# A change to a kernel

A Trainium2 kernel in Tile. Each change is traced through the code before it is run; then its result is given, and at the end why.

## The inputs

From the reference program:

~~~python
D_MODEL = 1024
BATCH = 1
SEQ = 2048
DEPTH = 1
D_MIX = D_MODEL
GLA_HEADS = 4
GLA_VW = D_MIX // 2
GLA_KW = GLA_VW // 2
GLA_DV = GLA_VW // GLA_HEADS
GLA_DK = GLA_KW // GLA_HEADS
GLA_GATE_RANK = 16
GLA_GATE_NORM = 16.0
GLA_CHUNK = 64
RWKV_VW = D_MIX - GLA_VW
RWKV_HEAD = 64
RWKV_HEADS = RWKV_VW // RWKV_HEAD
DECAY_LORA = 64
AAA_LORA = 64
GATE_LORA = 128
MV_LORA = 32
GN_EPS = 64e-5
D_FF = 128 * ((8 * D_MODEL // 3 + 127) // 128)
CONV_W = 3
NORM_EPS = 1e-6
N_MOD = 6
GLA_COLS = 2 * GLA_KW + 2 * GLA_VW + GLA_GATE_RANK
RWKV_COLS = 3 * RWKV_VW + DECAY_LORA + AAA_LORA + GATE_LORA
IN_COLS = GLA_COLS + RWKV_COLS
kernel_name = 'hybrid_gla_rwkv7_convffn_adaln'
_first_inputs = setup_inputs
_narrow_inputs = setup_inputs
~~~

The reference program's inputs, by name, type and shape:

~~~text
x: float32 [1, 2048, 1024]
c: float32 [1, 1024]
ada_w: float32 [1, 1024, 6144]
ada_b: float32 [1, 6144]
norm_mix_g: float32 [1, 1024]
w_in: float32 [1, 1024, 3344]
w_in_vres: float32 [0, 1024, 32]
gla_gk_up: float32 [1, 16, 256]
gla_gk_b: float32 [1, 256]
gla_norm_g: float32 [1, 128]
rwkv_mu: float32 [1, 1792]
rwkv_mu_vres: float32 [0, 32]
w_lora_up: float32 [1, 64, 512]
w0: float32 [1, 512]
a_lora_up: float32 [1, 64, 512]
a0: float32 [1, 512]
g_lora_up: float32 [1, 128, 512]
v_lora_up: float32 [0, 32, 512]
v0: float32 [0, 512]
k_k: float32 [1, 512]
k_a: float32 [1, 512]
r_k: float32 [1, 8, 64]
gn_g: float32 [1, 512]
gn_b: float32 [1, 512]
w_out: float32 [1, 1024, 1024]
norm_ffn_g: float32 [1, 1024]
ffn_up: float32 [1, 1024, 5632]
ffn_conv_w: float32 [1, 3, 5632]
ffn_conv_b: float32 [1, 5632]
ffn_down: float32 [1, 2816, 1024]
final_g: float32 [1024]
~~~

## The kernel

This version passes the check below. Parts that the changes do not touch are left out, as marked.

~~~python
from contextlib import ExitStack
import numpy as np
import concourse.bass as bass
import concourse.tile as tile
from concourse import mybir
from concourse._compat import with_exitstack
F32 = mybir.dt.float32
F32R = mybir.dt.float32r
BF16 = mybir.dt.bfloat16
U32 = mybir.dt.uint32
AF = mybir.ActivationFunctionType
ALU = mybir.AluOpType
P = 128
D = 1024
KT = 8
NB = 512
CQ = 128
NC_ = 2
NH = 22
# ... lines 20 to 34 left out
    def put(name, a):
        o, w = _CL[name]
        a = np.asarray(a, np.float32).reshape(a.shape[0], -1)
        assert a.shape[1] == w
        c[:a.shape[0], o:o + w] = a
    i = np.arange(P)
    j64 = np.arange(64)
    same = (i[:, None] // 64) == (i[None, :] // 64)
# ... lines 43 to 69 left out
_VL = {}
# ... lines 71 to 78 left out
def hybrid_kernel(ctx, tc, x, cst, vec, c_row, ada_t, w_in, w_v, w_first, w_z, gk_up, wa_up, g_up,
                  w_out, ffn_up, ffn_down, out, T=2048):
    nc = tc.nc
    NBLK = T // NB
    V = nc.vector
    A = nc.scalar
    G = nc.gpsimd
    PE = nc.tensor
    const = ctx.enter_context(tc.tile_pool(name="const", bufs=1))
    dram = ctx.enter_context(tc.tile_pool(name="dram", bufs=1, space=bass.MemoryType.DRAM))
    ph1 = ExitStack()
    psum_s = ctx.enter_context(tc.tile_pool(name="psum_s", bufs=2, space=bass.MemoryType.PSUM))
    pools = {"psum": ph1.enter_context(tc.tile_pool(name="psum1", bufs=2, space=bass.MemoryType.PSUM)), "g": 2}
    def transpose(out, in_):
        PE.transpose(out=out, in_=in_, identity=ident)
# ... lines 94 to 96 left out
    def bank(tag):
        own = tag in ("rs", "rj")
        return (psum_s if own else pools["psum"]).tile([P, 512], F32, name=tag + "_bank", tag=tag, bufs=1 if own else 2)
# ... lines 100 to 105 left out
    ident = const.tile([P, P], F32, name="ident")
# ... lines 107 to 112 left out
    x2d = [dram.tile([P, KT, NB], F32, name=f"x2_{b}") for b in range(NBLK)]
    mod = const.tile([P, 48], F32, name="mod")
    rn2 = const.tile([P, NBLK, 4], F32, name="rn2")
# ... lines 116 to 122 left out
    pools["w"] = ph1.enter_context(tc.tile_pool(name="wp1", bufs=2))
    pools["np"], pools["nst"], pools["nhl"], pools["nev"], pools["nx"] = 2, 4, 6, 3, 2
    pools["h"] = ph1.enter_context(tc.tile_pool(name="hp1", bufs=1))
# ... lines 126 to 129 left out
        def __init__(self, src, split=True, cols=1024, key=None, at=0, keep=True):
            n = pools["np"]
            step = 1024 // n
            self.step = step
            self.st, self.hi, self.lo = [], [], []
            for i in range((cols + step - 1) // step):
                w = min(step, cols - i * step)
                if split and (key, at + i) in kept:
                    pair = []
                    for s_, from_ in zip(("hi", "lo"), kept[key, at + i]):
                        t = pools["w"].tile([P, step], F32R, name="w_" + s_, tag="w" + s_, bufs=pools["nhl"])
                        nc.sync.dma_start(out=t.bitcast(F32), in_=from_)
                        pair.append(t)
                    self.hi.append(pair[0])
                    self.lo.append(pair[1])
                    continue
                t = pools["w"].tile([P, step], F32, name="w_st", tag="wst", bufs=pools["nst"])
                nc.sync.dma_start(out=t[:, 0:w], in_=src[:, i * step:i * step + w])
                self.st.append(t)
                if split:
                    hi = pools["w"].tile([P, step], F32R, name="w_hi", tag="whi", bufs=pools["nhl"])
                    lo = pools["w"].tile([P, step], F32R, name="w_lo", tag="wlo", bufs=pools["nhl"])
                    A.copy(out=hi[:, 0:w], in_=t[:, 0:w])
                    split_n[0] += 1
                    eng = G if split_n[0] % 3 == 0 else V
                    eng.tensor_tensor(out=lo[:, 0:w], in0=t[:, 0:w], in1=hi[:, 0:w].bitcast(F32), op=ALU.subtract)
                    self.hi.append(hi)
                    self.lo.append(lo)
                    if key is not None and keep:
                        to = []
                        for s_, t in (("hi", hi), ("lo", lo)):
                            d_ = dram.tile([P, step], F32, name=f"k{s_}_{len(kept)}")
                            (A if s_ == "hi" else nc.sync).dma_start(out=d_, in_=t.bitcast(F32))
                            to.append(d_)
                        kept[key, at + i] = to
# ... lines 165 to 174 left out
        ws = Weights(ada_t[ft], split=False).st
# ... lines 176 to 179 left out
        for ft in range(16, 48):
            ada_dot(ft)
            yield
        V.tensor_tensor(out=mod[:, 16:48], in0=acc2[:, 16:48], in1=acc2[:, 64:96], op=ALU.add)
        V.tensor_tensor(out=mod[:, 16:48], in0=mod[:, 16:48], in1=vcol("ada_b", 16, 32), op=ALU.add)
        V.scalar_tensor_tensor(out=mod[:, 32:40], in0=mod[:, 32:40], scalar=1.0, in1=vcol("norm_ffn_g", 0, 8), op0=ALU.add, op1=ALU.mult)
    def sum_tok(sums, ts=range(4)):
        ps = pools["norm"]()
# ... lines 188 to 190 left out
    def rstd_tok(r, ps, ts=range(4)):
        c = slice(ts[0], ts[-1] + 1)
        V.tensor_scalar(out=r[:, c], in0=ps[:, c], scalar1=1.0 / D, scalar2=EPS, op0=ALU.mult, op1=ALU.add)
        G.tensor_tensor(out=r[:, c], in0=r[:, c], in1=mhalf[:, c], op=ALU.pow)
    def spread(np_, r, ts=range(4)):
        ps = pools["norm"]()
        for t in ts:
            PE.matmul(out=ps[:, t * P:(t + 1) * P], lhsT=r[:, t:t + 1].broadcast_to([P, P]), rhs=ident, start=True, stop=True)
        rb = np_.tile([P, NB], F32, name="rbc", tag="ns", bufs=1)
        c = slice(ts[0] * P, (ts[-1] + 1) * P)
        A.copy(out=rb[:, c], in_=ps[:, c])
        return rb
    def add_square(np_, acc, src, first, eng):
        if first:
            A.activation(out=acc, in_=src, func=AF.Square)
        else:
            sq = (pools["sq"]() if "sq" in pools else np_.tile([P, NB], F32, name="x_sq", tag="sq", bufs=1))[:, 0:src.shape[1]]
            A.activation(out=sq, in_=src, func=AF.Square)
            eng.tensor_tensor(out=acc, in0=acc, in1=sq, op=ALU.add)
    def modulate(np_, src, rb, at, ks, h):
        for k in ks:
            hi, lo = hpair()
            h.append((hi, lo))
            xk = np_.tile([P, NB], F32, name="x_k", tag="xt", bufs=pools["nx"])
# ... lines 215 to 218 left out
    step = [0]
    def gemm3(ps, w, h):
        for k in range(KT):
            tc.cur_priority += step[0]
            wh, wl = w.pair(k * P, P)
            hi, lo = h[k]
# ... lines 225 to 231 left out
    V.tensor_scalar(out=omu, in0=vcol("mu", 0, 14), scalar1=-1.0, scalar2=1.0, op0=ALU.mult, op1=ALU.add)
# ... lines 233 to 236 left out
    def hpair():
        if "pair" in pools:
            return pools["pair"]()
        hi = pools["h"].tile([P, NB], F32R, name="h_hi", tag="hhi", bufs=pools["hb"])
        lo = pools["h"].tile([P, NB], F32R, name="h_lo", tag="hlo", bufs=pools["hb"])
# ... lines 242 to 244 left out
    def stats_a(b):
        src = lambda k: x[k, :, b * NB:(b + 1) * NB]
        acc = ap.tile([P, NB], F32, name="x_ss", tag="ns", bufs=1)
        for k in range(KT):
            xk = ap.tile([P, NB], F32, name="x_k", tag="xt", bufs=pools["nx"])
# ... lines 250 to 256 left out
    def stage_a(b, ks):
        src = lambda k: x[k, :, b * NB:(b + 1) * NB]
# ... lines 259 to 272 left out
    def values_tok(b, h, i):
        bks = [gbank(), gbank()]
        for c in range(2):
            w = Weights(w_v[i, c], key=("v", i, c), keep=b + 1 < NBLK)
            parts_ = [(k, t) for k in range(4) for t in range(4)] if c == 0 else [(k, t) for p_ in range(2) for k in range(4) for t in (2 * p_, 2 * p_ + 1)]
            for k, t in parts_:
                tc.cur_priority += step[0] // 4
                wh, wl = w.pair(k * 256, 256)
                hi, lo = (a_[:, t * P:(t + 1) * P] for a_ in h[4 * c + k])
# ... lines 282 to 287 left out
        for p_ in range(2):
# ... lines 289 to 339 left out
    def fill(n=0):
# ... lines 341 to 344 left out
        at = tc.cur_priority
        tc.cur_priority = at + lag[0]
        step[0] = 3 if n < 9 else 0
        for _ in range(n):
# ... lines 349 to 351 left out
        step[0] = 0
    def prep_d(b):
        h = []
        for k in range(KT):
            hi, lo = hpair()
            h.append((hi, lo))
            m = ap.tile([P, NB], F32, name="mx", tag=pools["mx"], bufs=pools["nev"])
            nc.sync.dma_start(out=m, in_=mixd[b][:, k, :])
            A.copy(out=hi, in_=m)
            V.tensor_tensor(out=lo, in0=m, in1=hi.bitcast(F32), op=ALU.subtract)
        return h
    def pair_gemm(wsrc, t0, name, h, keep):
        bks = [gbank(), gbank()]
        for c in range(2):
            ws = [Weights(wsrc[t][:, c * NB:(c + 1) * NB], cols=NB, key=(name, t), at=c, keep=keep) for t in (t0, t0 + 1)]
            for k in range(4):
                hi, lo = h[4 * c + k]
                for ps, w in zip(bks, ws):
                    wh, wl = w.pair(k * P, P)
# ... lines 371 to 374 left out
    def stage_d(b, h, acc=None, pair=False, before=None, after=None):
        if acc is None:
            acc = ap.tile([P, NB], F32, name="x_ss", tag="ns", bufs=1)
        bks = None
        for ft in range(KT):
            if pair and ft >= KT - 2:
                if bks is None:
                    if before is not None:
                        before()
                    bks = pair_gemm(w_out, ft, "out", h, True)
                ps = bks[ft - KT + 2]
                if ft == KT - 1:
                    bks = None
            elif pair and ft < 2:
                if ft == 0:
                    bks = pair_gemm(w_out, 0, "out", h, True)
                ps = bks[ft]
                if ft == 1:
                    bks = None
            else:
                ps = gbank()
                gemm3(ps, Weights(w_out[ft], key=("out", ft)), h)
            if ft == 0 and after is not None:
                after()
            xr = ap.tile([P, NB], F32, name="xr", tag="xt", bufs=pools["nx"])
            nc.sync.dma_start(out=xr, in_=x[ft, :, b * NB:(b + 1) * NB])
            V.scalar_tensor_tensor(out=xr, in0=ps, scalar=mod[:, 16 + ft:17 + ft], in1=xr, op0=ALU.mult, op1=ALU.add)
            add_square(ap, acc, xr, ft == 0, G)
            nc.sync.dma_start(out=x2d[b][:, ft, :], in_=xr)
            if ft < KT - 1:
                yield
        fin = lambda: rstd_tok(rn2[:, b], sum_tok(acc))
        if pair:
            return fin
        yield
        fin()
    cp = ph1.enter_context(tc.tile_pool(name="cp", bufs=1))
    cg = ph1.enter_context(tc.tile_pool(name="cg", bufs=1))
    late = ("rw_sv", "rw_uv", "rw_yq", "s_tmp", "hn_rkrj", "yf0", "yf1", "p1s", "g_up_sb", "rw_vc", "rw_pg", "rw_bv", "rw_ec",
            "rw_rbk", "rw_t", "rw_bkt", "rw_mab", "rw_y16", "rw_x32", "rw_z32")
    def ctile(shape, dt, name, tag=None, bufs=1):
        tag = tag or name
        early = tag.startswith("gl_") or tag in ("wlev", "gk_up_sb", "qz", "atf", "atd0", "atd1", "sc_row")
        return (cl if tag in late else cg if early else cp).tile(shape, dt, name=name, tag=tag, bufs=bufs)
    def cst1(shape, name, src=None, dt=F32):
# ... lines 420 to 423 left out
    slots = (("rw_bk", 1), ("rw_rbk", 2), ("rw_rbk", 2), ("gl_g", 1), ("gl_vt", 1))
# ... lines 425 to 429 left out
    scr = ctile([P, D], F32, name="sc_row")
# ... lines 431 to 442 left out
    A.activation(out=th, in_=scr, func=AF.Tanh, scale=0.5)
    V.scalar_tensor_tensor(out=scr, in0=th, scalar=1.0, in1=scr, op0=ALU.add, op1=ALU.mult)
    ss = ap.tile([P, NB], F32, name="x_ss", tag="ns", bufs=1)
# ... lines 446 to 456 left out
    rb = spread(ap, r0)
    b1 = const.tile([P, 8], F32, name="ada_b1")
    V.tensor_scalar(out=b1, in0=vcol("ada_b", 8, 8), scalar1=1.0, scalar2=None, op0=ALU.add)
    banks = [gbank(), gbank()] + [bank(t_) for t_ in ("gl", "gl", "rp", "rp", "rs", "rj")]
    h0 = []
    for k in range(KT):
        for ft in (8 + k, k):
# ... lines 464 to 466 left out
        V.tensor_scalar(out=mod[:, 8 + k:9 + k], in0=acc2[:, 8 + k:9 + k], scalar1=b1[:, k:k + 1], scalar2=vcol("norm_mix_g", k), op0=ALU.add, op1=ALU.mult)
        V.tensor_tensor(out=mod[:, k:k + 1], in0=acc2[:, k:k + 1], in1=vcol("ada_b", k), op=ALU.add)
        xk = x0[k]
        (V if k == 0 else G).tensor_tensor(out=xk, in0=xk, in1=rb, op=ALU.mult)
        hi, lo = hpair()
        A.activation(out=hi, in_=xk, func=AF.Identity, scale=mod[:, 8 + k:9 + k], bias=mod[:, k:k + 1])
        A.activation(out=xk, in_=xk, func=AF.Identity, scale=mod[:, 8 + k:9 + k], bias=mod[:, k:k + 1])
        V.tensor_tensor(out=lo, in0=xk, in1=hi.bitcast(F32), op=ALU.subtract)
        h0.append((hi, lo))
        w = Weights(w_first[k])
        for j in range(8):
            if j >= 4:
                wh, wl = w.pair(NB, NB)
# ... lines 480 to 484 left out
            wh, wl = w.pair(j * P, P)
# ... lines 486 to 501 left out
    g_up_sb = cst1([P, 512], "g_up_sb", g_up)
# ... lines 503 to 507 left out
        A.copy(out=wlev[:, i_ * 384:(i_ + 1) * 384], in_=wtmp)
    bones_r = cst1([P, P], "bones_r", dt=F32R)
    A.copy(out=bones_r, in_=cc("bones"))
    w0h = cst1([P, 4], "w0h")
    V.tensor_scalar(out=w0h, in0=vcol("w0", 0, 4), scalar1=0.5, scalar2=None, op0=ALU.mult)
    a0h = cst1([P, 4], "a0h")
    V.tensor_scalar(out=a0h, in0=vcol("a0", 0, 4), scalar1=0.5, scalar2=None, op0=ALU.mult)
    kah = cst1([P, 8], "kah")
    V.tensor_scalar(out=kah[:, 0:4], in0=vcol("k_a", 0, 4), scalar1=0.5, scalar2=None, op0=ALU.mult)
    V.tensor_scalar(out=kah[:, 4:8], in0=vcol("k_a", 0, 4), scalar1=-0.5, scalar2=1.0, op0=ALU.mult, op1=ALU.add)
    gng_h = cst1([P, 1], "gng_h")
    V.tensor_scalar(out=gng_h, in0=vcol("gla_norm_g"), scalar1=0.5, scalar2=None, op0=ALU.mult)
# ... lines 520 to 532 left out
    state = {}
    def gla(b, ch):
# ... lines 535 to 544 left out
        ps = bank("gl")
        PE.matmul(out=ps[:, 0:256], lhsT=z, rhs=gk_up_sb, start=True, stop=True)
        ga = ctile([P, 256], F32, name="gl_ga", tag="gl_ga")
        A.activation(out=ga, in_=ps[:, 0:256], func=AF.Abs)
        A.activation(out=ga, in_=ga, func=AF.Exp, scale=-1.0)
        A.activation(out=ga, in_=ga, func=AF.Ln, bias=1.0)
        V.scalar_tensor_tensor(out=ga, in0=ps[:, 0:256], scalar=0.0, in1=ga, op0=ALU.min, op1=ALU.subtract)
        gh = ctile([P, 2, 256], F32R, name="gl_gh", tag="gl_gh")
        A.copy(out=gh[:, 0], in_=ga)
        V.tensor_tensor(out=gh[:, 1], in0=ga, in1=gh[:, 0].bitcast(F32), op=ALU.subtract)
# ... lines 555 to 580 left out
        for f in range(2):
# ... lines 582 to 585 left out
            for par in range(2):
# ... lines 587 to 589 left out
                for hf in range(2):
                    a_ = hf * 64
                    PE.matmul(out=pv[a_:a_ + 32, 0, 32:64], lhsT=d[r, 2, a_:a_ + 32], rhs=d[r, 2, a_ + 32:a_ + 64], start=True, stop=True)
                for l in range(1, 7):
                    for hf in range(2):
                        hs = slice(hf * 64, hf * 64 + 64)
# ... lines 596 to 633 left out
        G.tensor_scalar(out=rn, in0=rn, scalar1=1.0 / 128.0, scalar2=EPS, op0=ALU.mult, op1=ALU.add)
        G.tensor_tensor(out=rn, in0=rn, in1=mhalf[:, 0:4], op=ALU.pow)
        V.tensor_tensor(out=osb, in0=opv, in1=rn.unsqueeze(2).broadcast_to([P, 4, P]), op=ALU.mult)
# ... lines 637 to 640 left out
        A.activation(out=osq, in_=gt, func=AF.Tanh, scale=0.5)
        V.scalar_tensor_tensor(out=osq, in0=osq, scalar=1.0, in1=gt, op0=ALU.add, op1=ALU.mult)
        V.scalar_tensor_tensor(out=osq, in0=xpv, scalar=gng_h[:, 0:1], in1=osq, op0=ALU.mult, op1=ALU.mult)
        nc.sync.dma_start(out=mixd[b][:, 0:4, cs], in_=osq)
    def qp(name, tag=None):
        return ctile([P, 4, CQ], F32, name=name, tag=tag or name, bufs=1)
    def head_norm(sq, tag, pre):
        ps = bank(tag)
# ... lines 649 to 654 left out
        G.tensor_tensor(out=rk, in0=rk, in1=mhalf, op=ALU.pow)
        rx = ctile([P, 8, 64], F32, name="hn_rx", tag="rw_e" if tag == "rp" else "s_tmp", bufs=1)
        A.copy(out=rx, in_=rk.unsqueeze(2).broadcast_to([P, 8, 64]))
# ... lines 658 to 663 left out
    def rwkv_p(b, q, n):
# ... lines 665 to 668 left out
        pg = ctile([P, CQ], F32, name="rw_pg", tag="rw_pg", bufs=2)
# ... lines 670 to 674 left out
        ps = bank("rp")
# ... lines 676 to 678 left out
        pv = ps.rearrange("p (x d) -> p x d", d=64)
        V.tensor_reduce(out=vm, in_=pv, axis=mybir.AxisListType.X, op=ALU.add)
        vc = ctile([P, 8, 64], F32, name="rw_vc", tag="rw_vc", bufs=2)
        V.scalar_tensor_tensor(out=vc, in0=vm.unsqueeze(2).broadcast_to([P, 8, 64]), scalar=-1.0 / 64.0, in1=pv, op0=ALU.mult, op1=ALU.add)
        lw, an, kp_ = qp("rw_lw"), qp("rw_an"), qp("rw_kp")
        A.activation(out=wa[0:64], in_=wa[0:64], func=AF.Tanh)
        psw, psa = bank("rp"), bank("rp")
        pw_ = psw.rearrange("p (j t) -> p j t", j=4)
        pv = psa.rearrange("p (j t) -> p j t", j=4)
# ... lines 688 to 692 left out
        G.tensor_scalar(out=lw, in0=lw, scalar1=-0.5 * DECAY, scalar2=-0.5 * DECAY, op0=ALU.mult, op1=ALU.add)
# ... lines 694 to 720 left out
        T_ = ctile([P, NC_, 4, 3, 64], F32, name="rw_t", tag="rw_t", bufs=2)
# ... lines 722 to 725 left out
        for par in range(2):
            r = slice(par * 64, par * 64 + 64)
            b0, k0 = (0, 64) if par == 0 else (64, 0)
# ... lines 729 to 735 left out
        for c in range(NC_):
# ... lines 737 to 741 left out
            for par in range(2):
                rb, rk_ = pars[par], pars[1 - par]
# ... lines 744 to 854 left out
    def rwkv_s(n):
        b, q = units[n]
        T_, rbk, yf, bkts, bv, pg, ec = (parts[n][k_] for k_ in ("T", "rbk", "yf", "bkts", "bv", "pg", "ec"))
# ... lines 858 to 861 left out
        for c in range(NC_):
# ... lines 863 to 868 left out
            for par in range(2):
                r = slice(par * 64, par * 64 + 64)
                A.copy(out=p1s[r, par], in_=pv[r, 0:4])
            ps = bank("rs")
# ... lines 873 to 876 left out
            for par in range(2):
                r = slice(par * 64, par * 64 + 64)
                A.copy(out=uv[r, par], in_=pv[r, 0:4])
            fill()
            ps = bank("rs")
# ... lines 882 to 886 left out
            for par in range(2):
                r = slice(par * 64, par * 64 + 64)
                V.tensor_tensor(out=svn[r, par], in0=pv[r, 0:4], in1=sv[r, par], op=ALU.add)
                V.tensor_tensor(out=svn[r, par], in0=svn[r, par], in1=ec[r, :, c:c + 1].broadcast_to([64, 4, 64]), op=ALU.mult)
            state["sv"] = svn
# ... lines 892 to 894 left out
            ps = bank("rs")
            pv = ps.rearrange("p (h d) -> p h d", h=8)
            for h in range(4):
                for par in range(2):
                    r = slice(par * 64, par * 64 + 64)
                    PE.matmul(out=pv[r, h, :], lhsT=sv[r, par, h, :], rhs=T_[r, c, h, 2, :], start=h == 0, stop=False)
            for h in range(4):
                for par in range(2):
                    r = slice(par * 64, par * 64 + 64)
                    PE.matmul(out=pv[r, h, :], lhsT=uv[:, par, h, :], rhs=rbk[:, c, par, h, :], start=False, stop=h == 3)
            A.copy(out=yq[:, :, c * 64:(c + 1) * 64], in_=pv[:, 0:4])
        if n % 4 != 3:
            rwkv_j(parts[n + 1], n + 1)
        ysq = ctile([P, 4, CQ], F32, name="rw_ysq", tag="s_tmp", bufs=1)
        A.activation(out=ysq, in_=yq, func=AF.Square)
        nx = head_norm(ysq, "rj", lambda o, i: V.tensor_scalar(out=o, in0=i, scalar1=1.0 / 64.0, scalar2=GN_EPS, op0=ALU.mult, op1=ALU.add))
        for j in range(4):
            V.scalar_tensor_tensor(out=yq[:, j], in0=yq[:, j], scalar=vcol("gn_g", j), in1=nx[:, j], op0=ALU.mult, op1=ALU.mult)
            V.scalar_tensor_tensor(out=yq[:, j], in0=yq[:, j], scalar=vcol("gn_b", j), in1=bv[:, j], op0=ALU.add, op1=ALU.add)
        A.activation(out=pg, in_=pg, func=AF.Tanh, scale=0.5)
        G.tensor_scalar(out=pg, in0=pg, scalar1=0.5, scalar2=0.5, op0=ALU.mult, op1=ALU.add)
# ... lines 916 to 926 stand in the diff
    units = [(b, q) for b in range(NBLK) for q in range(4)]
    nu = len(units)
    parts = {}
    def spare():
        hd = {0: prep_d(0)}
# ... lines 932 to 940 stand in the diff
                fill(100)
            nb = n // 4 + 1
            if nb == NBLK:
                lag[0] = 2000
                rate[0] = 0.55
            filler[0] = stage_b(nb) if nb < NBLK else spare()
    def prepare(n):
        parts[n] = rwkv_p(*units[n], n)
        rwkv_i(parts[n])
        for _ in range(ADA_N):
            next(rest, None)
# ... lines 952 to 958 left out
    for n in range(nu):
# ... lines 960 to 962 left out
        parts.pop(n)
# ... lines 964 to 966 left out
            gla(*units[m])
    fill(100)
    ph1.close()
    HB = 2
    NX = 5
    pools["mx"] = "xt"
    pools["psum"] = ctx.enter_context(tc.tile_pool(name="psum2", bufs=6, space=bass.MemoryType.PSUM, reuse_waits="tile"))
    pools["g"] = 6
    lp = ctx.enter_context(tc.tile_pool(name="lp", bufs=1, reuse_waits="tile"))
    h2p = ctx.enter_context(tc.tile_pool(name="h2p", bufs=4, reuse_waits="tile"))
    ap = ctx.enter_context(tc.tile_pool(name="np2", bufs=2, reuse_waits="tile"))
# ... lines 978 to 983 stand in the diff
    pools["ns"] = up
    ccar = lp.tile([P, 2 * NH, 2], F32, name="ccar", bufs=1)
    G.memset(ccar, 0.0)
    o_cw, _ = _VL["conv_w"]
# ... lines 988 to 994 stand in the diff
    def acct():
        return ap.tile([P, NB], F32, name="acc", tag="xt", bufs=NX)
    def split(t, pair, eng):
# ... lines 998 to 1055 stand in the diff
            nc.sync.dma_start(out=t, in_=src)
        return t
    wturn = [0]
    def parts_of(t, n=NB, down=False):
        pair = [pools["w"].tile([P, NB], F32R, name=f"w_{s_}", tag=f"w{s_}", bufs=pools["nhl"])[:, 0:n] for s_ in ("hi", "lo")]
        wturn[0] += 1
        split(t, pair, V if down or wturn[0] % 2 else G)
        return pair
    bg, idle = [], []
    def bg_step():
        if bg:
# ... lines 1067 to 1077 stand in the diff
            elif self.what == 2:
                u["a12"], u["a22"] = raw(half(j, 1)), raw(half(NH + j, 1))
            elif self.what == 6:
                u["s1"], u["s2"] = raw(), raw()
                G.tensor_tensor(out=u["s1"], in0=u["a21"], in1=u["a22"], op=ALU.add)
                G.tensor_tensor(out=u["s2"], in0=u["s1"], in1=u["a11"], op=ALU.add)
# ... lines 1084 to 1089 stand in the diff
        def mm(self):
            u, what = self.u, self.what
            bank_ = {1: "x", 2: "w", 3: "x", 4: "z", 5: "x", 6: "x", 7: "z"}[what]
            first, last = what in (1, 2, 7), what in (2, 3, 4)
            if first:
                u[bank_] = gbank()
            ps = self.ps = u[bank_]
            ops = self.hs[{1: "b11", 2: "b21", 3: "b22", 4: "t4", 5: "t1", 6: "t2", 7: "t3"}[what]]
            wh, wl = self.w
            for k in range(4):
                c = slice(k * P, (k + 1) * P)
# ... lines 1101 to 1107 stand in the diff
                n_ = {1: "c11", 6: "c21", 5: "c22", 3: "c12"}[self.what]
                u[n_] = ubt()
                A.copy(out=u[n_][:, 2:NB + 2], in_=self.ps)
            if self.what in (2, 4, 5):
                n_ = {2: "c11", 4: "c21", 5: "c22"}[self.what]
                o_ = u[n_][:, 2:NB + 2]
                V.tensor_tensor(out=o_, in0=u["z"] if self.what == 5 else self.ps, in1=o_, op=ALU.add)
            if self.what == 3:
                u["cg"] = [None, None]
                bg.extend(lambda i=i: conv(j, u, ("c11", "c12"), "cg", i) for i in range(2))
            if self.what == 4:
                u["cv"] = [None, None]
                bg.extend(lambda i=i: conv(NH + j, u, ("c21", "c22"), "cv", i) for i in range(2))
                bg.extend(lambda i=i: hidden(u, i, self.hid) for i in range(2))
    def conv(t, u, names, to, i):
        taps = [vt[:, o_cw + 44 * a_ + t:o_cw + 44 * a_ + t + 1] if t < NH else ncw[:, a_, t - NH:t - NH + 1] for a_ in range(3)]
        u_, u1 = u[names[i]], u[names[1]]
        if i == 0:
            G.tensor_copy(out=u_[:, 0:2], in_=ccar[:, t])
            G.tensor_copy(out=u1[:, 0:2], in_=u_[:, NB:NB + 2])
            G.tensor_copy(out=ccar[:, t], in_=u1[:, NB:NB + 2])
        cv = lp.tile([P, NB], F32, name="cv", tag="cv", bufs=4)
        A.activation(out=cv, in_=u_[:, 2:NB + 2], func=AF.Identity, scale=taps[2], bias=vcol("conv_b", t))
        V.scalar_tensor_tensor(out=cv, in0=u_[:, 1:NB + 1], scalar=taps[1], in1=cv, op0=ALU.mult, op1=ALU.add)
        V.scalar_tensor_tensor(out=cv, in0=u_[:, 0:NB], scalar=taps[0], in1=cv, op0=ALU.mult, op1=ALU.add)
        u[to][i] = cv
    def hidden(u, i, hid):
        cg, cv = u["cg"][i], u["cv"][i]
        th = lp.tile([P, NB], F32, name="th", tag="th", bufs=2)
        A.activation(out=th, in_=cg, func=AF.Tanh, scale=0.5)
        V.scalar_tensor_tensor(out=th, in0=th, scalar=1.0, in1=cg, op0=ALU.add, op1=ALU.mult)
        V.scalar_tensor_tensor(out=th, in0=th, scalar=0.5, in1=cv, op0=ALU.mult, op1=ALU.mult)
        hh, hl = (lp.tile([P, NB], F32R, name="h" + s_, tag="h" + s_, bufs=4 * HB) for s_ in "hl")
        A.copy(out=hh, in_=th)
        V.tensor_tensor(out=hl, in0=th, in1=hh.bitcast(F32), op=ALU.subtract)
        hid[i].append((hh, hl))
    accd = [[dram.tile([P, NB], F32, name=f"acc_{b}_{ft}") for ft in range(KT)] for b in range(NBLK)]
    def down(ft, w, hid, a_, c=slice(0, NB)):
        n = len(hid)
        ps = gbank()[:, c]
        a_ = a_[:, c]
        for j in range(n):
            wh, wl = (w_[:, j * P:(j + 1) * P] for w_ in w)
            hh, hl = (t_[:, c] for t_ in hid[j])
            PE.matmul(out=ps, lhsT=wh, rhs=hh, start=j == 0, stop=False)
            PE.matmul(out=ps, lhsT=wh, rhs=hl, start=False, stop=False)
# ... lines 1154 to 1161 stand in the diff
                self.shared["raw"] = raw(ffn_down[self.ft][:, k0 * P:k1 * P], (k1 - k0) * P)
        def prep(self):
# ... lines 1164 to 1177 stand in the diff
        def load(self):
            pass
        prep = post = load
    def run(slots):
        at, ahead_ = {"load": 0, "prep": 0}, {"load": 6, "prep": 3}
        for s, slot in enumerate(slots):
            for what in ("load", "prep"):
                while at[what] < min(len(slots), s + ahead_[what] + 1):
                    getattr(slots[at[what]], what)()
                    at[what] += 1
            slot.mm()
            slot.post()
            bg_step()
    def finish_head(b, sums, ts=range(4)):
        r = lp.tile([P, 4], F32, name="rn3", tag="rn3", bufs=2)
        rstd_tok(r, sum_tok(sums, ts), ts)
        return spread(up, r, ts)
    def finish_tile(b, ft, rb, acc=None, c=slice(0, NB)):
        if acc is None:
            a_ = acct()
            nc.sync.dma_start(out=a_, in_=accd[b][ft])
        else:
            a_ = acc[ft][:, c]
        if ft % 3 == 2:
            G.tensor_tensor(out=a_, in0=a_, in1=rb[:, c], op=ALU.mult)
            A.activation(out=a_, in_=a_, func=AF.Copy, scale=vcol("final_g", ft))
        else:
            V.scalar_tensor_tensor(out=a_, in0=a_, scalar=vcol("final_g", ft), in1=rb[:, c], op0=ALU.mult, op1=ALU.mult)
        nc.sync.dma_start(out=out[ft, :, b * NB + c.start:b * NB + c.stop], in_=a_)
    def finish_later(b, sums):
        rb = []
# ... lines 1209 to 1304 stand in the diff
    def fm(v):
        return np.asarray(v).reshape(-1, P).T
    def col_tiles(w):
        k, n = w.shape
        return ca(w.reshape(k // P, P, n // P, P).transpose(2, 1, 0, 3).reshape(n // P, P, k))
    ada_w, ada_b = f("ada_w")[0], f("ada_b")[0]
    w_in = f("w_in")[0]
    cw = f("ffn_conv_w")[0]
    mu = f("rwkv_mu")[0]
    vec = np.zeros((P, NVEC), np.float32)
    def put(n, a):
        o, w = _VL[n]
        assert a.shape == (P, w), (n, a.shape)
        vec[:, o:o + w] = a
    put("ada_b", fm(ada_b))
    put("norm_mix_g", fm(f("norm_mix_g")[0]))
    put("norm_ffn_g", fm(f("norm_ffn_g")[0]))
    put("gla_norm_g", fm(f("gla_norm_g")[0]))
    put("mu", fm(mu))
    for n in ("w0", "a0", "k_k", "k_a", "gn_g", "gn_b"):
        put(n, fm(f(n)[0]))
    put("r_k", fm(f("r_k")[0].reshape(-1)))
    put("conv_w", np.concatenate([fm(cw[j]) for j in range(3)], 1))
    put("conv_b", fm(f("ffn_conv_b")[0]))
    put("final_g", fm(f("final_g")))
    put("zone", (np.arange(P) == 16)[:, None])
    wz = np.zeros((KT, P, 32), np.float32)
    wz[:, :, 0:16] = w_in[:, 1536:1552].reshape(KT, P, 16)
# ... lines 1333 to 1335 left out
    return {
        "x": ca(f("x")[0].T.reshape(KT, P, -1)),
# ... lines 1338 to 1340 left out
        "ada_t": ca(ada_w.T.reshape(48, P, D)),
        "w_in": col_tiles(np.concatenate([w_in[:, 0:1536], w_in[:, 1552:]], 1)),
        "w_v": ca(w_in[:, 512:1024].reshape(2, 4, P, 2, 256).transpose(3, 0, 2, 1, 4).reshape(2, 2, P, D)),
        "w_first": ca(w_in[:, 0:D].reshape(KT, P, D)),
        "w_z": ca(wz.transpose(1, 0, 2).reshape(P, KT * 32)),
# ... lines 1346 to 1350 left out
        "ffn_down": col_tiles(f("ffn_down")[0]),
    }
def kernel(**inputs):
    import concourse.bacc as bacc
    from concourse.bass_utils import run_bass_kernel_spmd
# ... lines 1356 to 1363 left out
~~~

## The check

Each version is built for the chip and then run in the instruction-level simulator with its race detector on. The run must end, and the outputs must be finite and agree with the reference within bounds. A version can fail by a data race, a semaphore race, a deadlock, NaN or inf, wrong values, a read of memory that it has not written, or a refusal by the build. The simulator fills memory that was never written with NaN and refuses most reads of bytes that still belong to an earlier tile. Tile gives a tile its slot at its first write; tiles of one tag take their slots in the order in which the code first writes them, while other ready work may be reordered; a deadlock over slots is found when the kernel is built.

## Change 1, to the kernel above

~~~diff
--- before.py
+++ after.py
@@ -916,11 +916,51 @@
         ps = bank("rj")
         pv = ps.rearrange("p (j t) -> p j t", j=4)
         for j in range(4):
-            PE.matmul(out=pv[:, j, :], lhsT=g_up_sb[:, j * P:(j + 1) * P], rhs=pg, start=True, stop=True)
+            state["last"] = PE.matmul(out=pv[:, j, :], lhsT=g_up_sb[:, j * P:(j + 1) * P], rhs=pg, start=True, stop=True).ins
         V.tensor_tensor(out=yq, in0=pv, in1=yq, op=ALU.mult)
         nc.sync.dma_start(out=mixd[b][:, 4:8, cs], in_=yq)
         if n % 4 == 3 and n + 1 < len(units):
             rwkv_j(parts[n + 1], n + 1)
+    opd = [{n_: [dram.tile([P, NB], F32, name=f"op_{e}_{n_}_{k}") for k in range(4)] for n_ in ("b11", "b21", "t2", "t3", "t1", "b22", "t4")}
+           for e in range(NBLK // 2)]
+    places = {"x": lambda: pools["w"].tile([P, NB], F32, name="op_x", tag="wst", bufs=pools["nst"])}
+    op_r = {}
+    def operand_row(b, at):
+        ps = pools["norm"]()
+        for t in range(4):
+            PE.matmul(out=ps[:, t * P:(t + 1) * P], lhsT=rn2[:, b, t:t + 1].broadcast_to([P, P]), rhs=ident, start=True, stop=True)
+        A.copy(out=at, in_=ps)
+        op_r[b] = at
+    def op_load(src):
+        t = places["x"]()
+        nc.sync.dma_start(out=t, in_=src)
+        return t
+    def op_scale(b, q, t):
+        V.scalar_tensor_tensor(out=t, in0=t, scalar=mod[:, 32 + q:33 + q], in1=op_r[b], op0=ALU.mult, op1=ALU.mult)
+        A.activation(out=t, in_=t, func=AF.Identity, bias=mod[:, 24 + q:25 + q])
+        return t
+    def operand_one(e, k):
+        ts = [op_load(x2d[2 * e][:, q, :]) for q in (k, k + 4)]
+        def rest():
+            for t, q, n_ in zip(ts, (k, k + 4), ("b11", "b21")):
+                A.dma_start(out=opd[e][n_][k], in_=op_scale(2 * e, q, t))
+        return rest
+    def operand_two(e, k):
+        b12, b22 = (op_load(x2d[2 * e + 1][:, q, :]) for q in (k, k + 4))
+        b11, b21 = op_load(opd[e]["b11"][k]), op_load(opd[e]["b21"][k])
+        to = opd[e]
+        def rest():
+            op_scale(2 * e + 1, k, b12)
+            A.dma_start(out=to["b22"][k], in_=op_scale(2 * e + 1, k + 4, b22))
+            G.tensor_tensor(out=b11, in0=b11, in1=b12, op=ALU.subtract)
+            nc.sync.dma_start(out=to["t1"][k], in_=b11)
+            G.tensor_tensor(out=b12, in0=b22, in1=b12, op=ALU.subtract)
+            nc.sync.dma_start(out=to["t3"][k], in_=b12)
+            V.scalar_tensor_tensor(out=b22, in0=b22, scalar=-1.0, in1=b11, op0=ALU.mult, op1=ALU.subtract)
+            nc.sync.dma_start(out=to["t2"][k], in_=b22)
+            V.scalar_tensor_tensor(out=b21, in0=b22, scalar=-1.0, in1=b21, op0=ALU.mult, op1=ALU.subtract)
+            nc.sync.dma_start(out=to["t4"][k], in_=b21)
+        return rest
     filler[0] = stage_b(0)
     fill(100)
     rest = ada_rest()
@@ -932,9 +972,25 @@
         fin = None
         for b in range(NBLK - 1):
             nxt = (lambda b=b: hd.update({b + 1: prep_d(b + 1)})) if b + 1 < NBLK - 1 else None
-            fin = yield from stage_d(b, hd.pop(b), pair=True, before=nxt, after=fin)
+            work = stage_d(b, hd.pop(b), pair=True, before=nxt, after=fin)
+            steps = []
+            if b > 0:
+                if "row" not in op_r:
+                    op_r["row"] = ctile([P, D], F32, name="op_r", tag="sc_row")
+                steps.append(lambda b=b: operand_row(b - 1, op_r["row"][:, (b - 1) * NB:b * NB]))
+                steps += [lambda k=k, b=b: (operand_one if b == 1 else operand_two)(0, k)() for k in range(4)]
+            while True:
+                try:
+                    next(work)
+                except StopIteration as end:
+                    fin = end.value
+                    break
+                if steps:
+                    steps.pop(0)()
+                yield
             yield
-        fin()
+        with tc.issue_after(state["last"]):
+            fin()
     def boundary(n):
         if n % 4 == 0:
             if n > 0:
@@ -978,6 +1034,7 @@
     pools["w"] = ctx.enter_context(tc.tile_pool(name="wp2", bufs=2, reuse_waits="tile"))
     pools["np"], pools["nst"], pools["nhl"], pools["nev"], pools["nx"] = 2, 9, 4, NX, NX
     h0p = ctx.enter_context(tc.tile_pool(name="h0p", bufs=4, reuse_waits="tile"))
+    htp = ctx.enter_context(tc.tile_pool(name="htp", bufs=4, reuse_waits="tile"))
     h1p = ctx.enter_context(tc.tile_pool(name="h1p", bufs=4, reuse_waits="tile"))
     up = ctx.enter_context(tc.tile_pool(name="up", bufs=2, reuse_waits="tile"))
     pools["sq"] = lambda: lp.tile([P, NB], F32, name="th", tag="th", bufs=2)
@@ -988,7 +1045,7 @@
     ncw = lp.tile([P, 3, NH], F32, name="ncw", bufs=1)
     V.tensor_scalar(out=ncw, in0=vt[:, o_cw:o_cw + 132].rearrange("p (a t) -> p a t", a=3)[:, :, NH:2 * NH], scalar1=-1.0, scalar2=None, op0=ALU.mult)
     def hc(name):
-        pl = h2p if name in ("b22", "t4") else h0p if name == "t1" else h1p
+        pl = h2p if name in ("b22", "t4") else h0p if name == "t1" else htp if name in ("t2", "t3") else h1p
         return [pl.tile([P, NB], F32R, name=f"h_{s_}", tag=f"{name}_{s_}", bufs=4) for s_ in ("hi", "lo")]
     def ubt():
         return up.tile([P, NB + 2], F32, name="ub", tag="ub", bufs=6)
@@ -998,58 +1055,6 @@
         hi, lo = pair
         A.copy(out=hi, in_=t)
         eng.tensor_tensor(out=lo, in0=t, in1=hi.bitcast(F32), op=ALU.subtract)
-    turn = [0]
-    def either():
-        turn[0] += 1
-        return G if turn[0] % 3 == 0 else V
-    def operands_a(b):
-        rb = spread(up, rn2[:, b])
-        hs = {"b11": [], "b21": []}
-        def piece(k):
-            n_ = "b11" if k < 4 else "b21"
-            hi, lo = hc(n_)
-            hs[n_].append((hi, lo))
-            xk = ubt()[:, 0:NB]
-            nc.sync.dma_start(out=xk, in_=x2d[b][:, k, :])
-            V.scalar_tensor_tensor(out=xk, in0=xk, scalar=mod[:, 32 + k:33 + k], in1=rb, op0=ALU.mult, op1=ALU.mult)
-            A.activation(out=hi, in_=xk, func=AF.Identity, bias=mod[:, 24 + k:25 + k])
-            V.scalar_tensor_tensor(out=lo, in0=xk, scalar=mod[:, 24 + k:25 + k], in1=hi.bitcast(F32), op0=ALU.add, op1=ALU.subtract)
-        return hs, [lambda k=k: piece(k) for k in range(KT)]
-    def operands_b(b, hs):
-        rb = spread(up, rn2[:, b])
-        for n_ in ("t2", "t3", "t1", "b22", "t4"):
-            hs[n_] = []
-        def put(n_, t):
-            pair = hc(n_)
-            hs[n_].append(pair)
-            split(t, pair, either())
-        def whole(n_, k):
-            d = ubt()[:, 0:NB]
-            hi, lo = hs[n_][k]
-            either().tensor_tensor(out=d, in0=hi.bitcast(F32), in1=lo.bitcast(F32), op=ALU.add)
-            return d
-        def piece(k):
-            two = []
-            for q in (k, k + 4):
-                xk = ubt()[:, 0:NB]
-                nc.sync.dma_start(out=xk, in_=x2d[b][:, q, :])
-                V.scalar_tensor_tensor(out=xk, in0=xk, scalar=mod[:, 32 + q:33 + q], in1=rb, op0=ALU.mult, op1=ALU.mult)
-                A.activation(out=xk, in_=xk, func=AF.Identity, bias=mod[:, 24 + q:25 + q])
-                two.append(xk)
-            b12, b22 = two
-            c = ubt()[:, 0:NB]
-            V.tensor_tensor(out=c, in0=b22, in1=b12, op=ALU.subtract)
-            put("t3", c)
-            b11 = whole("b11", k)
-            V.scalar_tensor_tensor(out=c, in0=c, scalar=-1.0, in1=b11, op0=ALU.mult, op1=ALU.subtract)
-            put("t2", c)
-            G.tensor_tensor(out=b12, in0=b11, in1=b12, op=ALU.subtract)
-            put("t1", b12)
-            put("b22", b22)
-            b21 = whole("b21", k)
-            V.scalar_tensor_tensor(out=c, in0=c, scalar=-1.0, in1=b21, op0=ALU.mult, op1=ALU.subtract)
-            put("t4", c)
-        return [lambda k=k: piece(k) for k in range(4)]
     def raw(src=None, n=NB):
         t = pools["w"].tile([P, NB], F32, name="w_st", tag="wst", bufs=pools["nst"])[:, 0:n]
         if src is not None:
@@ -1067,11 +1072,23 @@
             bg.pop(0)()
         elif idle:
             idle.pop(0)()
+    class Feed:
+        def __init__(self, e, n_, k, hs, place):
+            self.e, self.n_, self.k, self.hs, self.place = e, n_, k, hs, place
+        def load(self):
+            self.t = self.place()[:, 0:NB]
+            nc.sync.dma_start(out=self.t, in_=opd[self.e][self.n_][self.k])
+        def split(self):
+            pair = hc(self.n_)
+            self.hs.setdefault(self.n_, []).append(pair)
+            split(self.t, pair, V)
     class Up:
-        def __init__(self, j, what, u, hs, hid):
-            self.j, self.what, self.u, self.hs, self.hid = j, what, u, hs, hid
+        def __init__(self, j, what, u, hs, hid, feed=()):
+            self.j, self.what, self.u, self.hs, self.hid, self.feed = j, what, u, hs, hid, feed
         def load(self):
             u, j = self.u, self.j
+            for f in self.feed:
+                f.load()
             half = lambda t, c: ffn_up[t][:, c * NB:(c + 1) * NB]
             if self.what == 1:
                 u["a11"], u["a21"] = raw(half(j, 0)), raw(half(NH + j, 0))
@@ -1084,6 +1101,8 @@
                 G.tensor_tensor(out=u["a21"], in0=u["a21"], in1=u["a11"], op=ALU.add)
         def prep(self):
             u = self.u
+            for f in self.feed:
+                f.split()
             if self.what == 3:
                 G.tensor_tensor(out=u["s2"], in0=u["s2"], in1=u["a12"], op=ALU.add)
             self.w = parts_of(u[{1: "a11", 2: "a12", 3: "s2", 4: "a22", 5: "s1", 6: "s2", 7: "a21"}[self.what]])
@@ -1101,7 +1120,7 @@
                 hi, lo = ops[k]
                 PE.matmul(out=ps, lhsT=wh[:, c], rhs=hi, start=first and k == 0, stop=False, skip_group_check=True)
                 PE.matmul(out=ps, lhsT=wh[:, c], rhs=lo, start=False, stop=False, skip_group_check=True)
-                PE.matmul(out=ps, lhsT=wl[:, c], rhs=hi, start=False, stop=last and k == 3, skip_group_check=True)
+                state["last"] = PE.matmul(out=ps, lhsT=wl[:, c], rhs=hi, start=False, stop=last and k == 3, skip_group_check=True).ins
         def post(self):
             u, j = self.u, self.j
             if self.what in (1, 3, 5, 6):
@@ -1154,8 +1173,8 @@
             PE.matmul(out=ps, lhsT=wl, rhs=hh, start=False, stop=j == n - 1)
         V.scalar_tensor_tensor(out=a_, in0=ps, scalar=mod[:, 40 + ft:41 + ft], in1=a_, op0=ALU.mult, op1=ALU.add)
     class Down:
-        def __init__(self, b, i, ft, group, hid, shared, sums=None):
-            self.b, self.i, self.ft, self.group, self.hid, self.shared, self.sums = b, i, ft, group, hid, shared, sums
+        def __init__(self, b, i, ft, group, hid, shared, sums=None, feed=()):
+            self.b, self.i, self.ft, self.group, self.hid, self.shared, self.sums, self.feed = b, i, ft, group, hid, shared, sums, feed
         def load(self):
             k0, k1 = self.group
             if self.i == 0:
@@ -1164,14 +1183,18 @@
             k0, k1 = self.group
             if self.i == 0:
                 self.shared["w"] = parts_of(self.shared["raw"], (k1 - k0) * P, down=True)
+            for f in self.feed:
+                f.load()
             self.a_ = acct()
             nc.sync.dma_start(out=self.a_, in_=x2d[self.b][:, self.ft, :] if k0 == 0 else accd[self.b][self.ft])
         def mm(self):
             down(self.ft, self.shared["w"], self.hid[self.i], self.a_)
         def post(self):
             if self.sums is not None:
-                add_square(ap, self.sums[self.i], self.a_, self.ft == 0, V)
+                add_square(ap, self.sums[self.i], self.a_, self.ft == 0, G if self.i else V)
             nc.sync.dma_start(out=accd[self.b][self.ft], in_=self.a_)
+            for f in self.feed:
+                f.split()
     class Other:
         def __init__(self, f):
             self.mm = f
@@ -1209,96 +1232,146 @@
         idle.append(lambda: rb.append(finish_head(b, sums)))
         idle.extend(lambda ft=ft: finish_tile(b, ft, rb[0]) for ft in range(KT))
     kgroups = ((0, 2), (2, 6), (6, 10), (10, 14), (14, 18), (18, 22))
-    def down_slots(e, g, hid, sums=None):
+    def down_slots(e, g, hid, sums=None, feed=()):
         slots = []
         for ft in range(KT):
             shared = {}
-            slots += [Down(e * HB + i, i, ft, g, hid, shared, sums) for i in range(HB)]
+            slots += [Down(e * HB + i, i, ft, g, hid, shared, sums, feed[ft * HB + i:ft * HB + i + 1]) for i in range(HB)]
         return slots
-    def stage_e(e, hs):
-        bs_ = range(e * HB, (e + 1) * HB)
-        hids = {g: [[], []] for g in kgroups}
-        group_of = {j: g for g in kgroups for j in range(*g)}
-        us = [{} for _ in range(NH)]
-        slots = []
-        U = lambda j, what: slots.append(Up(j, what, us[j], hs, hids[group_of[j]]))
-        for j in range(NH):
-            U(j, 1)
-            U(j, 2)
+    def cvt():
+        return lp.tile([P, NB], F32, name="cv", tag="cv", bufs=4)
+    def last_block():
+        wait = [Feed(0, n_, k, hs[0], cvt) for n_ in ("t2", "t3", "t1") for k in range(4)]
+        gen = []
+        def begin():
+            at = iter(["b22"] * 4 + ["t4"] * 4)
+            pools["pair"] = lambda: hc(next(at))
+            gen.append(stage_d(NBLK - 1, prep_d(NBLK - 1), lp.tile([P, NB], F32, name="d_ss", tag="fs", bufs=HB)))
+            for f in wait[:2]:
+                f.load()
+        def one(ft):
+            next(gen[0], None)
+            for f in wait[2 * ft:2 * ft + 2]:
+                f.split()
+            for f in wait[2 * ft + 2:2 * ft + 4]:
+                f.load()
+        def end():
+            with tc.issue_after(state["last"]):
+                for _ in gen[0]:
+                    pass
+        return [Other(begin)] + [Other(lambda ft=ft: one(ft)) for ft in range(KT)], Other(end)
+    def made_ahead(e):
+        open_ = []
+        def step(f):
+            for r in open_:
+                r()
+            open_[:] = [f()] if f is not None else []
+        def first(f, b):
+            with tc.issue_after(state["last"]):
+                operand_row(b, up.tile([P, NB], F32, name="rbc", tag="ns", bufs=1))
+            return f()
+        zones = []
+        for i, f in enumerate((operand_one, operand_two)):
+            fs = [lambda k=k, f=f: f(e, k) for k in range(4)]
+            fs[0] = lambda g=fs[0], b=2 * e + i: first(g, b)
+            zones.append([Other(lambda f=f: step(f)) for f in fs + [None]])
+        return zones
+    hs = [{} for _ in range(NBLK // HB)]
+    hids = [{g: [[], []] for g in kgroups} for _ in hs]
+    group_of = {j: g for g in kgroups for j in range(*g)}
+    us = [[{} for _ in range(NH)] for _ in hs]
+    sums = [None] * len(hs)
+    slots = []
+    def U(e, j, what, *feed):
+        slots.append(Up(j, what, us[e][j], hs[e], hids[e][group_of[j]], feed))
+    def feeds(e, n_, place):
+        return [Feed(e, n_, k, hs[e], place) for k in range(4)]
+    def begin(e):
+        U(e, 0, 1, *feeds(e, "b11", acct if e else ubt))
+        U(e, 0, 2, *feeds(e, "b21", acct if e else ubt))
+        U(e, 1, 1)
+        U(e, 1, 2)
+    def stage_e(e):
+        if e == 0:
+            begin(0)
+            work, end = last_block()
+            slots.extend(work)
+        U(e, 0, 6)
+        U(e, 0, 7)
+        if e == 0:
+            slots.append(end)
+        U(e, 0, 5)
+        U(e, 0, 3, *(feeds(e, "b22", acct) if e == 0 else ()))
+        U(e, 1, 6)
+        U(e, 0, 4, *feeds(e, "t4", acct))
+        U(e, 1, 7)
+        U(e, 1, 5)
+        more = e + 1 < len(hs)
+        zones = made_ahead(e + 1) if more else [[], []]
+        for j in range(2, NH):
+            aside = zones[0] if 4 <= j < 7 else zones[1] if 8 <= j < 11 else []
+            U(e, j, 1)
+            U(e, j, 2)
             if j > 1 and group_of[j - 2] != group_of[j - 1]:
-                slots += down_slots(e, group_of[j - 2], hids[group_of[j - 2]])
-            if j > 0:
-                U(j - 1, 3)
-            U(j, 6)
-            if j > 0:
-                U(j - 1, 4)
-            U(j, 7)
-            U(j, 5)
-        last = kgroups[-1]
-        k0, k1 = last
-        more = (e + 1) * HB < NBLK
-        sums = [lp.tile([P, NB], F32, name="x_ss", tag="fs", bufs=HB) for _ in bs_]
+                slots.extend(down_slots(e, group_of[j - 2], hids[e][group_of[j - 2]]))
+            U(e, j - 1, 3)
+            U(e, j, 6)
+            if aside:
+                slots.append(aside.pop(0))
+            U(e, j - 1, 4)
+            U(e, j, 7)
+            U(e, j, 5)
+            if aside:
+                slots.append(aside.pop(0))
+        U(e, NH - 1, 3)
+        U(e, NH - 1, 4)
         if more:
-            U(NH - 1, 3)
-            U(NH - 1, 4)
-            nxt = {}
-            def d_begin():
-                places = iter(["t2"] * 4 + ["t3"] * 4)
-                pools["pair"] = lambda: hc(next(places))
-                nxt["d"] = stage_d(NBLK - 1, prep_d(NBLK - 1), lp.tile([P, NB], F32, name="d_ss", tag="cv", bufs=4))
-            def d_step(ft):
-                next(nxt["d"], None)
-                if ft == 0:
-                    nxt["h"], pieces = operands_a((e + 1) * HB)
-                    bg.extend(pieces)
-            def d_end():
-                for _ in nxt["d"]:
-                    pass
-                bg.extend(operands_b((e + 1) * HB + 1, nxt["h"]))
-            slots.append(Other(d_begin))
-            slots += [Other(lambda ft=ft: d_step(ft)) for ft in range(KT)]
-            slots.append(Other(d_end))
-            slots += down_slots(e, last, hids[last], sums)
-            run(slots)
-            while bg:
-                bg_step()
-            for i, b in enumerate(bs_):
-                finish_later(b, sums[i])
-            return nxt["h"]
-        U(NH - 1, 3)
-        U(NH - 1, 4)
-        run(slots)
-        while bg:
-            bg_step()
-        while idle:
-            bg_step()
-        wplace, aplace = iter(["b11"] * 4 + ["b21"] * 4), iter(["t2"] * 4 + ["t3"] * 4)
-        ws, acc = [], [[], []]
+            begin(e + 1)
+            last = kgroups[-1]
+            def flush():
+                while bg:
+                    bg_step()
+                sums[e][:] = [lp.tile([P, NB], F32, name="x_ss", tag="fs", bufs=HB) for _ in range(HB)]
+            sums[e] = []
+            slots.append(Other(flush))
+            fs = [f for n_ in ("t2", "t3", "t1", "b22") for f in feeds(e + 1, n_, ubt)]
+            slots.extend(down_slots(e, last, hids[e][last], sums[e], fs))
+            def later():
+                for i in range(HB):
+                    finish_later(e * HB + i, sums[e][i])
+            slots.append(Other(later))
+    pools["norm"] = lambda: bank("rj")
+    places["x"] = acct
+    for e in range(len(hs)):
+        stage_e(e)
+    run(slots)
+    while bg:
+        bg_step()
+    while idle:
+        bg_step()
+    bs_, last = range((len(hs) - 1) * HB, NBLK), kgroups[-1]
+    k0, k1 = last
+    sums = [lp.tile([P, NB], F32, name="x_ss", tag="fs", bufs=HB) for _ in bs_]
+    hid = hids[-1][last]
+    wplace, aplace = iter(["b11"] * 4 + ["b21"] * 4), iter(["t2"] * 4 + ["t3"] * 4)
+    ws, acc = [], [[], []]
+    for ft in range(KT):
+        pair = hc(next(wplace))
+        split(raw(ffn_down[ft][:, k0 * P:k1 * P]), pair, V)
+        ws.append(pair)
+        tag = next(aplace)
+        for i, s_ in enumerate(("hi", "lo")):
+            a_ = htp.tile([P, NB], F32, name="acc", tag=f"{tag}_{s_}", bufs=4)
+            nc.sync.dma_start(out=a_, in_=accd[bs_[i]][ft])
+            acc[i].append(a_)
+    for i, ts in [(i, range(4)) for i in range(HB - 1)] + [(HB - 1, range(2)), (HB - 1, range(2, 4))]:
+        c = slice(ts[0] * P, (ts[-1] + 1) * P)
         for ft in range(KT):
-            pair = hc(next(wplace))
-            split(raw(ffn_down[ft][:, k0 * P:k1 * P]), pair, V)
-            ws.append(pair)
-            tag = next(aplace)
-            for i, s_ in enumerate(("hi", "lo")):
-                a_ = h1p.tile([P, NB], F32, name="acc", tag=f"{tag}_{s_}", bufs=4)
-                nc.sync.dma_start(out=a_, in_=accd[bs_[i]][ft])
-                acc[i].append(a_)
-        for i, ts in [(i, range(4)) for i in range(HB - 1)] + [(HB - 1, range(2)), (HB - 1, range(2, 4))]:
-            c = slice(ts[0] * P, (ts[-1] + 1) * P)
-            for ft in range(KT):
-                down(ft, ws[ft], hids[last][i], acc[i][ft], c)
-                add_square(ap, sums[i][:, c], acc[i][ft][:, c], ft == 0, V)
-            rb = finish_head(bs_[i], sums[i], ts)
-            for ft in range(KT):
-                finish_tile(bs_[i], ft, rb, acc[i], c)
-    hs, pieces = operands_a(0)
-    for p_ in pieces:
-        p_()
-    for p_ in operands_b(1, hs):
-        p_()
-    pools["norm"] = lambda: bank("rj")
-    for e in range(NBLK // HB):
-        hs = stage_e(e, hs)
+            down(ft, ws[ft], hid[i], acc[i][ft], c)
+            add_square(ap, sums[i][:, c], acc[i][ft][:, c], ft == 0, V)
+        rb = finish_head(bs_[i], sums[i], ts)
+        for ft in range(KT):
+            finish_tile(bs_[i], ft, rb, acc[i], c)
 def layout(inputs):
     f = lambda n: np.asarray(inputs[n])
     ca = np.ascontiguousarray
~~~

### Trace

1. The hunks in order.
 - (a) `rwkv_s`: `state["last"]`; new DRAM tiles `opd`; helpers `operand_row`, `operand_one`, `operand_two`; `places["x"]` on tag `wst`.
 - (b) `spare`: row tile on `sc_row`, up to five steps per block, `fin` under `issue_after`.
 - (c) New pool `htp`; `hc` sends t2/t3 there instead of to `h1p`.
 - (d) `operands_a` and `operands_b` go.
 - (e) `Feed` class; `Up` and `Down` take `feed`; `Up.mm` sets `state["last"]`; one `add_square` moves to G for i = 1.
 - (f) One slot list for both stages: `begin`, `last_block`, `made_ahead`, a new `stage_e`, a single `run`. Tags touched include `wst` (9), `ub` (6), `xt` (5), `cv` (4), `fs` (2), `whi`/`wlo` (4), `hc` tags (4), bank rj.

2. Hunk (b): is `rn2[:, b - 1]` written before `operand_row` reads it? With b = 1, the first `next(work)` runs ft = 0, including `after()`, which is block 0's `fin`. Only after that yield does `steps.pop(0)()` run. `stage_d` with `pair=True` yields for ft = 0..6, so 7 times, and there are 5 steps: all run. With b = 2 the same holds for `rn2[:, 1]`. `op_r["row"]` is [P, 1024]; columns 0:512 serve b = 1 and 512:1024 serve b = 2. `mod[:, 24:40]` comes from the same final run of `ada_rest` that writes `mod[:, 16:24]`, which `stage_d` reads earlier. Closed by `next(work)` standing before the pop.

3. Algebra of `operand_two`. The old values are t3 = b22 - b12, t2 = -t3 - b11, t1 = b11 - b12, t4 = -t2 - b21. In the new code b11 becomes t1 = b11 - b12, b12 becomes b22 - b12 = t3, b22 becomes -b22 - t1 = b12 - b22 - b11 = t2, and b21 becomes -t2 - b21 = t4. These are equal. `A.dma_start(out=to["b22"][k]...)` is traced before b22 is overwritten, so the dependency is tracked. Every key written exists in `opd`. Four `wst` tiles are live in phase 1 with `nst` = 4, and no fifth is asked for inside the closure. This closes.

4. Hunk (c): four tags t2/t3 hi/lo with bufs 4 leave `h1p` and enter `htp`; the sum is unchanged, so no space sum is needed. The final part takes its accumulators from `htp` under the same tags with the same shape.

5. Hunk (e): inside `Feed.split`, the name `split` resolves to the enclosing function, since class scope is not searched. `self.place()[:, 0:NB]` fits `ubt` (NB+2), `acct` and `cvt`. In `last_block`, 12 feeds are split two at a time by one(0)..one(5), before `U(0, 0, 6)` reads t2. Eight `next` calls reach the last yield of `stage_d`, and `end` runs `fin`. This closes.

6. Slots of `ub` at the start: b11 takes 4 and b21 asks for 4 more, with 6 slots. The seventh write waits for b11[0], whose `split` needs only an `hc` slot that is free. The same shape arises on `xt` for e = 1: 8 tiles on 5 slots, released by splits that need no other `xt` tile. No cycle.

7. Slots of `wst` in phase 2: `raw` uses `bufs=pools["nst"]`, set to 9. Who holds them?
 - what = 1: `u["a11"], u["a21"] = raw(...), raw(...)`.
 - what = 2: a12, a22.
 - what = 6: `u["s1"], u["s2"] = raw(), raw()`.
 Last accesses: a11 in the what-6 load (s2 = s1 + a11, then a21 += a11); a21 in prep 7; a12 in prep 3, with s2; a22 in prep 4; s1 in prep 5; s2 in prep 3.

8. Old order as calibration. For most j the slots are (j,1), (j,2), (j-1,3), (j,6), (j-1,4), (j,7), (j,5). When (j,6) loads, the most that can be held is: j's a11, a21, a12, a22 = 4; j-1's a12, s2, a22 = 3; new s1, s2 = 2. Total 9, exactly `nst`. At j = 0 it was 4 + 2 = 6. The constant 9 is thus explained by the passing order.

9. New order. `begin(0)` appends (0,1), (0,2), (1,1), (1,2). Then come 9 `Other` slots, whose `load` is `pass`; `stage_d` inside them uses `Weights(w_out[ft], key=("out", ft))`, all kept from phase 1, so on `whi`/`wlo` and not on `wst`. Then comes (0,6). First writes on `wst` in code order:
 - 1 to 4: a11_0, a21_0, a12_0, a22_0
 - 5 to 8: a11_1, a21_1, a12_1, a22_1
 - 9: s1_0
 - 10: s2_0
 Nine slots are filled when s2_0 needs one. Can any of the nine be released without s2_0?

10. Each holder is tested.
 - a11_0 is read by `G.tensor_tensor(out=u["s2"], in0=u["s1"], in1=u["a11"], ...)`, which is the very instruction that first writes s2_0. Not released.
 - a12_0 is last read by `u["s2"] + u["a12"]` in prep (0,3), which needs s2_0.
 - a21_0: `a21 += a11` could run early, but its last read is prep (0,7), through `parts_of`. That makes a `whi`/`wlo` pair after the pair of prep (0,6), and the pair of (0,6) is first written from s2_0. First writes on one tag keep code order, so (0,7)'s pair cannot be written first.
 - s1_0 (prep (0,5)) and a22_0 (prep (0,4)) stand behind the same `whi` pair.
 - a11_1 is last read in load (1,6), which writes s1_1 and s2_1, tiles later on `wst` than s2_0.
 - a12_1 needs s2_1 in prep (1,3).
 - a21_1 and a22_1 are last read in preps (1,7) and (1,4), behind the blocked `whi` pair.
 None is free. s2_0 waits for a slot whose release waits for s2_0.

11. Could the loader's timing avoid it? `run` loads 6 ahead and preps 3 ahead, which changes only where instructions are traced. The preps of (0,1), (0,2), (1,1), (1,2) do run, but a11_0, a12_0, a11_1 and a12_1 each have a later reader, so none of the four is released. Priority or engine choice does not change the count of 10 against 9.

12. The second stage repeats it: `begin(1)` puts 8 tiles on `wst`, the 16 `Down` slots rotate `raw` through the ninth, and then `U(1, 0, 6)` asks for two. It meets the same 10, so this is no single start-up accident. For most j from 2 on, the count returns to 9.

13. Remaining places. `sums[e]` is one list object handed to `down_slots` and filled in place by `flush` before any `post`; the later rebinding of `sums` follows the draining of `idle`. `fs` has 2 slots: d_ss is released by `end` long before the x_ss pair. `pools["norm"]` is set to bank rj before `run`. `add_square` on G touches only SBUF. Nothing here fails earlier.

14. Weighing: values, ranges and DRAM ordering all close. The one fault is the `wst` cycle at the load of slot (0,6), certain on every schedule because it rests on counts and first-write order. The forecast is that slot allocation finds a deadlock when the kernel is built.

Verdict before the run: it deadlocks (chance of passing: 5 in 100).

### Result

The version deadlocked.

~~~text
DeadlockException: Deadlock detected!
Tile w_st_18558 (needed by I-18560, InstTensorTensor from kernel.py::1100) is waiting for a slot of tag 'wst' of pool 'wp2' (bufs=9); all of that tag's slots are held by w_st_18272, w_st_18274, w_st_18284, w_st_18286, w_st_18288, w_st_18290, w_st_18292, w_st_18294, w_st_18557.
Tile h_hi_18893 (needed by I-18895, InstTensorCopy from kernel.py::1056) is waiting for a slot of tag 'b22_hi' of pool 'h2p' (bufs=4); all of that tag's slots are held by h_hi_18402, h_hi_18408, h_hi_18414, h_hi_18420.
Tile xr_18815 (needed by I-18816, InstDMACopy from kernel.py::400) is waiting for a slot of tag 'xt' of pool 'np2' (bufs=5); all of that tag's slots are held by acc_18770, acc_18772, acc_18774, acc_18776, xr_18755.
If the tiles on a line above must be live at the same time, raise bufs= for their tag or give some of them another tag.
  line 1433, in kernel: with tile.TileContext(nc, schedule_with_timeline_sim=True) as tc:
~~~

## Trying a fix

Steps 9 and 10 found it: w_st_18558 is s2_0, first written at line 1100, and w_st_18557 among the nine holders is s1_0. The b22_hi and xt lines follow from the blocked pair. Building s2 in a11's tile during prep saves one slot per unit, without growing SBUF.

~~~diff
--- before.py
+++ after.py
@@ -1096,7 +1096,6 @@
                 u["a12"], u["a22"] = raw(half(j, 1)), raw(half(NH + j, 1))
             elif self.what == 6:
-                u["s1"], u["s2"] = raw(), raw()
+                u["s1"] = raw()
                 G.tensor_tensor(out=u["s1"], in0=u["a21"], in1=u["a22"], op=ALU.add)
-                G.tensor_tensor(out=u["s2"], in0=u["s1"], in1=u["a11"], op=ALU.add)
                 G.tensor_tensor(out=u["a21"], in0=u["a21"], in1=u["a11"], op=ALU.add)
         def prep(self):
@@ -1104,4 +1103,7 @@
             for f in self.feed:
                 f.split()
+            if self.what == 6:
+                u["s2"] = u["a11"]
+                G.tensor_tensor(out=u["s2"], in0=u["s1"], in1=u["s2"], op=ALU.add)
             if self.what == 3:
                 G.tensor_tensor(out=u["s2"], in0=u["s2"], in1=u["a12"], op=ALU.add)
~~~

Both begins now leave eight tiles, and s1 takes the ninth; the Down loads of stage 1 also fit one at a time. Prep 6 follows prep 1, so a11 is split before it is overwritten; in load 6 it would not be for j from 2. The four b22 feeds leave one xt slot for xr, enough in turn. The remaining risk is a fault on ub, xt or in the values that the deadlock hid. Chance of passing: 80 in 100.

The patched version passed the check.

The run bears out the count on `wst`; the patched version was not run on a chip. The patch cures the fault and keeps the new slot order, but holds a11 until prep 3 and forms s2 three slots later. Raising `nst` is another place, untested. "for j from 2" is too wide: `Down` slots intervene at j = 3, 7, 11, 15, 19. "the Down loads of stage 1" are stage 0's, queued after `begin(1)`.

## Why change 1 failed

The rule comes from the check's text: Tile gives a tile its slot at its first write, in code order within a tag. So a slot can come free only if the last reader of its tile can run without the write that waits. Before the change, `U(j, 6)` for j = 0 came before any slot of j = 1, so 4 + 2 = 6 tiles sufficed there.

On a chip. The build stops while the instructions are being ordered, so no program exists and nothing reaches a chip.

The trace in hindsight. The forecast was right, and steps 9 and 10 decided it. Step 7's last access of a11 holds for the two units that `begin` starts. For most later j it is false, because load 6 is traced before prep 1 there; the count in step 10 does not change. Step 6 treated `xt` only for the operands loaded by `begin(1)`; the b22 operands loaded at (0,3), which share `xt` with `xr`, were not followed, and the message lists that wait. The patched version keeps the sizes of `b22_hi` and `xt` and passes, so those waits were consequences. The pass also settles, for this check, the risk that the try left open on `ub`, `xt` and the values. Step 12's repeat in the second stage was not shown separately, because the build stopped at the first. Step 2's claim about when `mod[:, 24:40]` is complete rests partly on left-out lines.

To carry over. When the slots of a software pipeline are reordered so that more loads come before the slot that consumes them, recount the shared tag's tiles at each first write, and count a slot as free only if its last reader can run without that very write.
